# A change to a kernel

A Trainium2 kernel in Tile. Each change is traced through the code before it is run; then its result is given, and at the end why.

## The inputs

From the reference program:

~~~python
D_MODEL = 1024
BATCH = 1
SEQ = 512
DEPTH = 1
PLE_DIM = 256
D_FF = 2816
MLA_HEADS = 8
MLA_NOPE = 64
MLA_ROPE = 32
MLA_QK = MLA_NOPE + MLA_ROPE
MLA_V = 64
MLA_Q_RANK = 256
MLA_KV_RANK = 128
ROPE_THETA = 10000.0
DIFF_HEADS = 4
DIFF_QK = 64
DIFF_V = 2 * DIFF_QK
MIX_WIDTH = MLA_HEADS * MLA_V + DIFF_HEADS * DIFF_V
IN_SIZES = (MLA_Q_RANK, MLA_KV_RANK, MLA_ROPE,
            DIFF_HEADS * 2 * DIFF_QK, DIFF_HEADS * 2 * DIFF_QK, DIFF_HEADS * DIFF_V)
N_IN = sum(IN_SIZES)
IN_OFFSETS = [int(v) for v in np.cumsum(IN_SIZES)[:-1]]
Q_BLOCK = 128
EPS = 1e-6
kernel_name = "hybrid_mla_diffattn_macaron_encoder"
~~~

The reference program's inputs, by name, type and shape:

~~~text
x: float32 [1, 512, 1024]
p: float32 [1, 1, 512, 256]
g_ffn1: float32 [1, 1024]
w_ffn1_gate: float32 [1, 1024, 2816]
w_ffn1_up: float32 [1, 1024, 2816]
w_ffn1_down: float32 [1, 2816, 1024]
g_mix: float32 [1, 1024]
w_in: float32 [1, 1024, 1952]
g_q_lat: float32 [1, 256]
w_q_up: float32 [1, 256, 768]
g_kv_lat: float32 [1, 128]
w_kv_up: float32 [1, 128, 1024]
g_mla_q: float32 [1, 96]
g_mla_k: float32 [1, 96]
g_diff_q: float32 [1, 64]
g_diff_k: float32 [1, 64]
lambda_q1: float32 [1, 64]
lambda_k1: float32 [1, 64]
lambda_q2: float32 [1, 64]
lambda_k2: float32 [1, 64]
g_diff_sub: float32 [1, 128]
w_out: float32 [1, 1024, 1024]
g_ffn2: float32 [1, 1024]
w_ffn2_gate: float32 [1, 1024, 2816]
w_ffn2_up: float32 [1, 1024, 2816]
w_ffn2_down: float32 [1, 2816, 1024]
g_ple_in: float32 [1, 1024]
w_ple_gate: float32 [1, 1024, 1024]
b_ple_gate: float32 [1, 1024]
w_ple_proj: float32 [1, 256, 1024]
g_ple_out: float32 [1, 1024]
~~~

## The kernel

This version passes the check below. Parts that the changes do not touch are left out, as marked.

~~~python
import math
from contextlib import ExitStack
import concourse.bass as bass
import concourse.tile as tile
from concourse import mybir
from concourse._compat import with_exitstack
F32 = mybir.dt.float32
F32R = mybir.dt.float32r
AF = mybir.ActivationFunctionType
ALU = mybir.AluOpType
AX = mybir.AxisListType
P = 128
S = 512
DM = 1024
KT = DM // P
TT = S // P
DFF = 2816
NF = DFF // P
FGROUPS = ((0, 4, True), (4, 6, False), (10, 6, False), (16, 6, False))
RAWS = 3
HS = S // 2
NH = 8
NOPE = 64
ROPE = 32
QK = NOPE + ROPE
DH = 4
EPS = 1e-6
LAMBDA_INIT = 0.8 - 0.6 * math.exp(-0.3 * 0)
BLK = 1024
FILL_PRE = "TTTTTTTTTTTTTKTKTKTTT"
FILL_MID = "TKK"
FILL_STEPS = ("T", "TT", "TT", "TT", "T", "") + ("E", "") * 8
HEADS = "DDMDMDMMMMMM"
GC = {"ffn1": 0, "mix": 8, "ffn2": 16, "ple_in": 24, "ple_out": 32, "b_ple": 40,
      "q_lat": 48, "kv_lat": 50, "sub": 51, "dq": 52, "dk": 53, "mq": 54, "mk": 55}
NGC = 56
CC = {"ident": 0, "dist": 128, "cos": 1024, "sin": 1152, "ones": 1280, "invn": 1281, "epsq": 1284}
NCC = 1286
@with_exitstack
def encoder_layer(ctx, tc, xT, pT, wst, gcols, rows, consts, out):
    nc = tc.nc
    MM = nc.tensor.matmul
    const = ctx.enter_context(tc.tile_pool(name="const", bufs=1))
    sm = ctx.enter_context(tc.tile_pool(name="sm", bufs=4))
    nrm = ctx.enter_context(tc.tile_pool(name="nrm", bufs=1))
    rawp = ctx.enter_context(tc.tile_pool(name="rawp", bufs=RAWS))
    hlp = ctx.enter_context(tc.tile_pool(name="hlp", bufs=3))
    pgp = ctx.enter_context(tc.tile_pool(name="pgp", bufs=27))
    ET = mybir.EngineType
    ctx.enter_context(tc.manual_schedule(engines={ET.PE}))
    IN_ORDER = {ET.PE, ET.DVE, ET.Activation, ET.Pool}
    psp = ctx.enter_context(tc.tile_pool(name="psp", bufs=8, space=bass.MemoryType.PSUM))
    drp = ctx.enter_context(tc.tile_pool(name="drp", bufs=1, space=bass.MemoryType.DRAM))
    scope = {}
    def open_scope(**bufs):
        scope["stack"] = ExitStack()
        for k, n in bufs.items():
            scope[k] = scope["stack"].enter_context(tc.tile_pool(name=k, bufs=n, reuse_waits="tile"))
    def close_scope():
        scope["stack"].close()
    def t2(name, dt=F32):
        return scope["t2p"].tile([P, S], dt, tag="t2", name=name)
    def page(name, shape=(P, 2, S), dt=F32R, pool=None):
        return (pool or pgp).tile(list(shape), dt, tag="pg", name=name)
    def psum(name):
        return psp.tile([P, S], F32, tag="ps", name=name)
    UP = (768, 768, BLK)
    st = {"off": P * sum(UP), "raws": 0, "time": 0.0}
    def split(dst_h, dst_l, src):
        nc.scalar.copy(dst_h, src)
        nc.vector.tensor_sub(dst_l, src, dst_h.bitcast(F32))
    def sub(dst_l, src, dst_h):
        nc.vector.tensor_sub(dst_l, src, dst_h.bitcast(F32))
    def take(n):
        src = wst[st["off"]:st["off"] + P * n].rearrange("(p c) -> p c", p=P)
        st["off"] += P * n
        return src
    def raw_tile(name="raw"):
        return rawp.tile([P, BLK], F32, tag="raw", name=name)
    def hl_tile(which, name="hl", dt=F32R):
        return (hlp if which == 0 else scope["hlq"]).tile([P, 2, BLK], dt, tag="hl", name=name)
    held = [0, 0]
    class Chunk:
        def __init__(self, n, which=0):
            self.n, self.which = n, which
            self.loads = [self.load]
            self.steps = [(0.1, self.cast, 1), (1.2 * n / BLK, self.low, 0)]
        def load(self):
            self.raw = raw_tile()
            nc.sync.dma_start(out=self.raw[:, :self.n], in_=take(self.n))
        def cast(self):
            self.hl = hl_tile(self.which)
            nc.scalar.copy(self.hl[:, 0, :self.n], self.raw[:, :self.n])
        def low(self):
            c = slice(0, self.n)
            sub(self.hl[:, 1, c], self.raw[:, c], self.hl[:, 0, c])
            st["raws"] -= 1
            self.out = self.hl
        def release(self):
            held[self.which] -= 1
    class Unit:
        LO, HI = slice(0, S), slice(S, BLK)
        def __init__(self, which):
            self.which = which
            self.loads = [self.load_b, self.load_a]
            self.steps = [(0.0, self.sums, 0), (0.0, self.cast_a, 1), (1.2, self.cast_b, 1), (1.2, self.low_b, 0),
                          (0.0, self.cast_c, 0), (0.7, self.low_c, 0), (0.0, self.cast_s, 1), (1.2, self.low_s, 0)]
        def load_b(self):
            self.s0, self.s1 = take(BLK), take(BLK)
            self.rb, self.rc = raw_tile("rb"), t2("rc")
            nc.sync.dma_start(out=self.rb, in_=self.s1)
            nc.sync.dma_start(out=self.rc, in_=self.s0[:, self.LO])
        def load_a(self):
            self.ra = raw_tile("ra")
            nc.sync.dma_start(out=self.ra, in_=self.s0)
        def sums(self):
            nc.gpsimd.dma_start(out=self.rb[:, self.LO], in_=self.s1[:, self.HI], accum_op=ALU.add)
            nc.gpsimd.dma_start(out=self.rc, in_=self.s1[:, self.LO], accum_op=ALU.add)
        def cast_a(self):
            self.xa = hl_tile(self.which, "xa")
            nc.scalar.copy(self.xa[:, 0, :], self.ra)
        def cast_b(self):
            self.xb = hl_tile(self.which, "xb")
            nc.scalar.copy(self.xb[:, 0, :], self.rb)
            sub(self.xa[:, 1, :], self.ra, self.xa[:, 0, :])
        def low_b(self):
            ra, LO, HI = self.ra, self.LO, self.HI
            sub(self.xb[:, 1, :], self.rb, self.xb[:, 0, :])
            nc.gpsimd.tensor_add(ra[:, LO], ra[:, LO], self.rb[:, LO])
            nc.gpsimd.tensor_add(ra[:, HI], ra[:, HI], ra[:, LO])
            st["raws"] -= 1
        def cast_c(self):
            self.xc = page("xc")
            nc.scalar.copy(self.xc[:, 0, :], self.rc)
        def low_c(self):
            sub(self.xc[:, 1, :], self.rc, self.xc[:, 0, :])
        def cast_s(self):
            self.xs = hl_tile(self.which, "xs")
            nc.scalar.copy(self.xs[:, 0, :], self.ra)
        def low_s(self):
            sub(self.xs[:, 1, :], self.ra, self.xs[:, 0, :])
            st["raws"] -= 1
            xa, xb, xc, xs = self.xa, self.xb, self.xc, self.xs
            self.out = [(xa, 0), (xa, S), (xb, 0), (xb, S), (xc, 0), (xs, 0), (xs, S)]
        def release(self):
            held[self.which] -= 3
    items = []
    def ffn_items():
        for f0, n, plain in FGROUPS:
            if plain:
                items.extend(Chunk(BLK) for _ in range(2 * n))
            else:
                items.extend(Unit(u % 2) for u in range(n))
            items.extend(Chunk(n * P, 0 if m < KT // 2 else 1) for m in range(KT))
    ffn_items()
    items.extend(Chunk(2 * 416) for _ in range(4))
    items.extend(Chunk(BLK) for _ in range(12))
    items.extend(Chunk(BLK) for _ in range(2))
    items.extend(Chunk(BLK) for _ in range(8))
    ffn_items()
    items.extend(Chunk(BLK) for _ in range(KT))
    loads = [ld for it in items for ld in it.loads]
    loads.reverse()
    items.reverse()
    ready, used = [], []
    def load_ahead():
        while loads and st["raws"] < RAWS:
            st["raws"] += 1
            loads.pop()()
    def advance():
        if not items:
            return False
        it = items[-1]
        cost, fn, tiles = it.steps[0]
        if held[it.which] + tiles > 3:
            return False
        held[it.which] += tiles
        it.steps.pop(0)
        fn()
        st["time"] -= cost
        if not it.steps:
            ready.append(items.pop())
        load_ahead()
        return True
    def slot(us, ahead=3):
        st["time"] = min(st["time"] + us, 1.5)
        load_ahead()
        while st["time"] > 0 and len(ready) < ahead and advance():
            pass
    def nxt(ahead=0):
        if used:
            used.pop().release()
        load_ahead()
        while not ready:
            assert advance()
        it = ready.pop(0)
        used.append(it)
        while len(ready) < ahead and advance():
            pass
        return it.out
    def chunk():
        return nxt(2)
    open_scope(t2p=10, hlq=3)
    in_order = ExitStack()
    in_order.enter_context(tc.manual_schedule(engines=IN_ORDER))
    cst = const.tile([P, NCC], F32, name="cst")
    gc = const.tile([P, NGC], F32, name="gc")
    def pairs(name):
        out_ = []
        for t in range(KT):
            if t % 2 == 0:
                pg_ = page(f"{name}{t}", dt=F32)
            out_.append(pg_[:, t % 2, :])
        return out_
    zero = t2("zero")
    nc.vector.memset(zero[:, :P], 0.0)
    pw = psum("pw")
    for _ in range(10):
        MM(pw[:, :P], lhsT=zero[:, :P], rhs=zero[:, :P], start=True, stop=True)
    warm = const.tile([P, 1], F32, name="warm")
# ... lines 221 to 223 left out
    row = const.tile([P, 320], F32, name="row")
    ident = cst[:, CC["ident"]:CC["ident"] + P]
    ones = cst[:, CC["ones"]:CC["ones"] + 1]
    mhalf = const.tile([P, 64], F32, name="mhalf")
    nc.gpsimd.memset(mhalf, -0.5)
    def g(name, t=0):
        return gc[:, GC[name] + t:GC[name] + t + 1]
    def rsqrt(dst, src):
        n = 1
        for d in src.shape[1:]:
            n *= d
        m = mhalf[:, :n]
        if len(src.shape) == 3:
            m = m.rearrange("p (a b) -> p a b", b=src.shape[2])
        nc.gpsimd.tensor_tensor(out=dst, in0=src, in1=m, op=ALU.pow)
    def rsqrt_act(dst, src):
        nc.scalar.activation(dst, src, AF.Sqrt)
        nc.vector.reciprocal(dst, dst)
        t = sm.tile(list(src.shape), F32, tag="nwt", name="nwt", bufs=2)
        nc.vector.tensor_mul(t, dst, dst)
        nc.vector.tensor_mul(t, t, src)
        nc.vector.tensor_scalar(t, t, -0.5, 1.5, op0=ALU.mult, op1=ALU.add)
        nc.vector.tensor_mul(dst, dst, t)
    def square_sum(acc, src, first, eng=None):
        if first:
            nc.scalar.activation(acc, src, AF.Square)
        else:
            sq = t2("sq")
            nc.scalar.activation(sq, src, AF.Square)
            (eng or nc.gpsimd).tensor_add(acc, acc, sq)
    def bcast_cols(ps, r4):
        for j in range(TT):
            nc.tensor.transpose(out=ps[:, j * P:(j + 1) * P],
                                in_=r4[:, j:j + 1].broadcast_to([P, P]), identity=ident)
    def col_rsqrt(acc, n, cs=None):
        ps = psum("ps_ss")
        for j in range(TT):
            MM(ps[:, j:j + 1], lhsT=acc[:, j * P:(j + 1) * P], rhs=ones, start=True, stop=True)
        v4 = sm.tile([P, TT], F32, tag="v4", name="v4")
        if cs is None:
            nc.vector.tensor_scalar(v4, ps[:, :TT], 1.0 / n, EPS, op0=ALU.mult, op1=ALU.add)
        else:
            nc.vector.scalar_tensor_tensor(out=v4, in0=ps[:, :TT], scalar=1.0 / n, in1=cs,
                                           op0=ALU.mult, op1=ALU.mult)
            nc.vector.tensor_mul(v4, v4, cs)
            nc.vector.tensor_scalar_add(v4, v4, EPS)
        r4 = sm.tile([P, TT], F32, tag="r4", name="r4")
        rsqrt(r4, v4)
        if cs is not None:
            nc.gpsimd.tensor_mul(r4, r4, cs)
        return r4
    def row_bcast(r4, rbc=None):
        ps = psum("ps_bc")
        bcast_cols(ps, r4)
        if rbc is None:
            rbc = nrm.tile([P, S], F32, tag="rbc", name="rbc")
        nc.scalar.copy(rbc, ps)
        return rbc
    class Norm:
        def __init__(self, name, eng=None):
            self.name = name
            self.eng = eng
            self.act = []
            self.acc = nrm.tile([P, S], F32, tag="acc", name="acc")
        def add(self, t, square=True):
            a = page(f"act_{self.name}{t}")
            nc.scalar.activation(a[:, 0, :], h[t], AF.Copy, scale=g(self.name, t))
            nc.vector.scalar_tensor_tensor(out=a[:, 1, :], in0=h[t], scalar=g(self.name, t),
                                           in1=a[:, 0, :].bitcast(F32),
                                           op0=ALU.mult, op1=ALU.subtract)
            self.act.append(a)
            if square:
                self.square(t)
        def square(self, t):
            square_sum(self.acc, h[t], t == 0, self.eng)
    def mm3(ps, wh, wl, ah, al, start, stop, **kw):
        MM(ps, lhsT=wh, rhs=ah, start=start, stop=False, **kw)
        MM(ps, lhsT=wh, rhs=al, start=False, stop=False, **kw)
        MM(ps, lhsT=wl, rhs=ah, start=False, stop=stop, **kw)
    def proj(ps, w, acts, col0=0):
        n = len(acts)
        for k in range(n):
            c = slice((col0 + k) * P, (col0 + k + 1) * P)
            mm3(ps, w[:, 0, c], w[:, 1, c], acts[k][:, 0, :], acts[k][:, 1, :], k == 0, k == n - 1)
    n1 = Norm("ffn1")
    pe_dram = drp.tile([KT, P, S], F32, name="pe_dram")
    rpe = const.tile([P, TT], F32, name="rpe")
    first = []
    for _ in range(2):
        it = items.pop()
        loads.pop()
        it.raw, it.hl, it.src = raw_tile(), hl_tile(0), take(BLK)
        held[0] += 1
        first.append(it)
    def piece(it, a, b):
        nc.scalar.copy(it.hl[:, 0, a:b], it.raw[:, a:b])
        sub(it.hl[:, 1, a:b], it.raw[:, a:b], it.hl[:, 0, a:b])
    half = [(0, S), (S, BLK)]
    nc.scalar.dma_start(out=first[0].raw[:, :S], in_=first[0].src[:, :S])
    nc.scalar.activation(warm, warm, AF.Silu)
    nc.sync.dma_start(out=h[0], in_=xT[0])
    nc.sync.dma_start(out=first[1].raw[:, :S], in_=first[1].src[:, :S])
    for t in range(1, 4):
        nc.sync.dma_start(out=h[t], in_=xT[t])
    for it in first:
        nc.sync.dma_start(out=it.raw[:, S:], in_=it.src[:, S:])
    for t in range(4, KT):
        nc.sync.dma_start(out=h[t], in_=xT[t])
    st["raws"] = 2
    load_ahead()
    piece(first[0], 0, S)
    n1.add(0, False)
# ... lines 336 to 338 left out
    for it in first:
        piece(it, S, BLK)
    st["raws"] = 0
    for t in range(4, KT):
        n1.add(t, False)
    load_ahead()
    nc.sync.dma_start(out=cst, in_=consts)
    nc.sync.dma_start(out=row, in_=rows.partition_broadcast(P))
    early = [psum("ps_g"), psum("ps_u")]
    for k in range(KT):
        c = slice(k * P, (k + 1) * P)
        for ps, it in zip(early, first):
            mm3(ps, it.hl[:, 0, c], it.hl[:, 1, c], n1.act[k][:, 0, :], n1.act[k][:, 1, :], k == 0, k == KT - 1)
    while len(ready) < 1:
        advance()
    for t in range(KT):
        n1.square(t)
        if t == 3:
            slot(3.0)
    held[0] -= 2
    def pe_norm():
        pe_acc = t2("pe_acc")
        for m in range(KT):
            pe = t2("pel")
            nc.gpsimd.dma_start(out=pe, in_=pe_dram[m])
            square_sum(pe_acc, pe, m == 0)
            yield
        r4 = col_rsqrt(pe_acc, DM)
        nc.vector.tensor_copy(out=rpe, in_=r4)
        yield
    class Forms:
        N1, T2, N3, N4 = range(4)
        B11, B21, B22 = (0, 0), (4, 0), (4, HS)
        def __init__(self, name, rbc):
            self.name, self.rbc = name, rbc
            self.sa = [None] * KT
            self.pg = [[None] * 4 for _ in range(2)]
        def build(self, kp):
            def v(t):
                return t.rearrange("p (a b) -> p a b", b=HS)
            def put(i, src):
                pg_ = page(f"fm{i}")
                d = pg_.rearrange("p x (a b) -> p x a b", b=HS)
                split(d[:, 0], d[:, 1], src)
                self.pg[kp][i] = pg_
            y = hl_tile(1, "y", F32)
            ks = (2 * kp, 2 * kp + 1, 2 * kp + 4, 2 * kp + 5)
            for i, k in enumerate(ks):
                nc.vector.scalar_tensor_tensor(out=y[:, i // 2, (i % 2) * S:(i % 2 + 1) * S], in0=h[k],
                                               scalar=g(self.name, k), in1=self.rbc, op0=ALU.mult, op1=ALU.mult)
                yield
            q = [y[:, i].rearrange("p (a b) -> p a b", b=S) for i in range(2)]
            b11, b12 = q[0][:, :, :HS], q[0][:, :, HS:]
            b21, b22 = q[1][:, :, :HS], q[1][:, :, HS:]
            n1, t2_, n3, n4 = [v(t2(f"f{i}")) for i in range(4)]
            nc.gpsimd.tensor_sub(n1, b11, b12)
            nc.gpsimd.tensor_sub(n3, b12, b22)
            for i, k in enumerate(ks):
                self.sa[k] = page(f"sa{k}")
                split(self.sa[k][:, 0, :], self.sa[k][:, 1, :], y[:, i // 2, (i % 2) * S:(i % 2 + 1) * S])
                yield
            nc.vector.tensor_add(t2_, b22, n1)
            put(self.N1, n1)
            yield
            nc.vector.tensor_sub(n4, b21, t2_)
            put(self.T2, t2_)
            yield
            put(self.N3, n3)
            yield
            put(self.N4, n4)
            yield
        def at(self, i, k):
            if isinstance(i, tuple):
                c = slice(i[1], i[1] + HS)
                pg_ = self.sa[i[0] + k]
            else:
                c = slice((k % 2) * HS, (k % 2 + 1) * HS)
                pg_ = self.pg[k // 2][i]
            return pg_[:, 0, c], pg_[:, 1, c]
    MUL = 12 * 0.12
    def seven(forms, after=None):
        F_ = Forms
        A11, A12, S1, A22, S3, S2, S4 = nxt()
        r1, r2, r3 = psum("r1"), psum("r2"), psum("r3")
        q1, q2, q3 = t2("q1"), t2("q2"), t2("q3")
        lo, hi = slice(0, HS), slice(HS, S)
        def mul(r, left, i, start):
            x, c0 = left
            for k in range(4):
                c = slice(c0 + k * P, c0 + (k + 1) * P)
                bh, bl = forms.at(i, k)
                mm3(r[:, lo], x[:, 0, c], x[:, 1, c], bh, bl, start and k == 0, k == 3, skip_group_check=True)
        mul(r2, S2, F_.T2, True)
        slot(MUL)
        mul(r1, A11, F_.B11, True)
        nc.scalar.copy(q1[:, lo], r1[:, lo])
        nc.vector.tensor_sub(q1[:, hi], q1[:, lo], r2[:, lo])
        slot(MUL - 0.42)
        mul(r3, S1, F_.N1, True)
        nc.vector.tensor_add(q2[:, lo], r3[:, lo], q1[:, lo])
        slot(MUL - 0.42)
        mul(r2, S3, F_.N3, False)
        nc.vector.tensor_sub(q3[:, hi], r2[:, lo], q2[:, lo])
        slot(MUL - 0.42)
        mul(r1, A12, F_.B21, False)
        after(0, r1[:, lo])
        mul(r3, S4, F_.B22, False)
        nc.vector.tensor_add(q2[:, hi], r3[:, lo], q1[:, hi])
        after(1, q2[:, hi])
        mul(r2, A22, F_.N4, False)
        nc.vector.tensor_sub(q3[:, lo], r2[:, lo], q1[:, lo])
        after(2, q3)
    def ffn(norm, after, side=None, early=None):
        st_ = {}
        def put_ht(v, hts):
            ht = page("ht")
            split(ht[:, 0, :], ht[:, 1, :], v)
            hts.append(ht)
        def evac(psg, psu, hts):
            rbc = st_["rbc"]
            a = t2("a")
            nc.vector.tensor_mul(a, psg, rbc)
            nc.scalar.activation(a, a, AF.Silu)
            v = t2("v")
            nc.vector.tensor_mul(v, psu, rbc)
            nc.vector.tensor_mul(v, a, v)
            put_ht(v, hts)
        def pair(hts):
            a0 = t2("a0")
            box = {}
            def gate(i, c):
                if i < 2:
                    nc.scalar.activation(a0[:, i * HS:(i + 1) * HS], c, AF.Silu)
                    slot(MUL - 0.42 * i)
                else:
                    nc.scalar.activation(c, c, AF.Silu)
                    box["a1"] = c
                    slot(MUL - 0.42)
            def up(i, c):
                if i < 2:
                    nc.vector.tensor_mul(a0[:, i * HS:(i + 1) * HS], c, a0[:, i * HS:(i + 1) * HS])
                    slot(MUL - 0.42 * (i + 1))
                else:
                    nc.vector.tensor_mul(c, c, box["a1"])
                    put_ht(a0, hts)
                    put_ht(c, hts)
                    slot(MUL - 2.5)
            seven(forms, gate)
            seven(forms, up)
        forms = builder = None
        def build(n):
            for _ in range(n):
                if builder is not None:
                    next(builder, None)
        for gi, (f0, n, plain) in enumerate(FGROUPS):
            hts = []
            if plain:
                late = []
                for f in range(n):
                    if f == 0 and early is not None:
                        psg, psu = early
                    else:
                        psg = psum("ps_g")
                        proj(psg, nxt(), norm.act)
                        slot(5.4)
                        if f == 1:
                            st_["r4"] = col_rsqrt(norm.acc, DM)
                        build(2)
                        psu = psum("ps_u")
                        proj(psu, nxt(), norm.act)
                        slot(3.5)
                    late.append((psg, psu, hts))
                    if f == 1:
# ... lines 512 to 514 left out
                    if f > 0:
# ... lines 516 to 518 left out
                        build(3)
            else:
                build(99)
                for f in range(0, n, 2):
                    pair(hts)
            for m in range(KT):
                ps = psum("ps_d")
                proj(ps, nxt(), hts)
                nc.vector.scalar_tensor_tensor(out=h[m], in0=ps, scalar=0.5, in1=h[m],
                                               op0=ALU.mult, op1=ALU.add)
                last = gi == len(FGROUPS) - 1
                if last:
                    after(m)
                elif side is not None and gi > 0:
                    next(side, None)
                slot(0.68 * n - (1.5 if last else 0.75))
                build(2)
    nmix = Norm("mix")
    h_dram = drp.tile([KT, P, S], F32, name="h_dram")
    def after1(m):
        nmix.add(m)
        nc.scalar.dma_start(out=h_dram[m], in_=h[m])
    ffn(n1, after1, early=early)
    in_order.close()
    close_scope()
    open_scope(t2p=16, pgx=3)
    deferred = []
    def later(n, fn):
        deferred.append([n, fn])
    def tick():
        for d in deferred:
            d[0] -= 1
        for d in [d for d in deferred if d[0] <= 0]:
            deferred.remove(d)
            d[1]()
    def in_cols(ncol, evac):
        pss = [psum("ps_in") for tt in range(TT)]
        for kk in range(KT // 2):
            w = chunk()
            for tt in range(TT):
# ... lines 559 to 567 left out
                tick()
                yield 1.3
    lraw, lraw_pg = [], []
    segs = ((0, 256), (256, 384), (384, 416))
    lss = sm.tile([P, TT, 3], F32, tag="lss", name="lss", bufs=1)
    lr = sm.tile([P, TT, 3], F32, tag="lr", name="lr", bufs=1)
    invn = cst[:, CC["invn"]:CC["invn"] + 3]
    def evac_c0(tt, ps):
# ... lines 576 to 579 left out
        lraw.append(lr_)
        junk = t2("junk")
        nc.scalar.activation(junk[:, :416], lr_[:, :416], AF.Square)
        for i, (a, b) in enumerate(segs):
# ... lines 584 to 588 left out
    gcm = const.tile([P, 4], F32, name="gcm")
# ... lines 590 to 593 left out
    nc.vector.tensor_scalar_mul(gcm[:, 2:3], g("dq"), -64 ** -0.5)
    nc.vector.tensor_scalar_mul(gcm[:, 3:4], g("sub"), 1.0 - LAMBDA_INIT)
    trig = const.tile([P, 4, TT, ROPE], F32, name="trig")
    HR = ROPE // 2
    nc.vector.tensor_scalar_mul(row[:, :ROPE], row[:, :ROPE], 2.0 ** -0.5)
    for i in range(2):
        def gr(lo, hi):
            return row[:, i * ROPE + lo:i * ROPE + hi].unsqueeze(1).broadcast_to([P, TT, hi - lo])
        cosv = cst[:, CC["cos"]:CC["cos"] + TT * ROPE].rearrange("p (t r) -> p t r", r=ROPE)
        sinv = cst[:, CC["sin"]:CC["sin"] + TT * ROPE].rearrange("p (t r) -> p t r", r=ROPE)
        nc.gpsimd.tensor_mul(trig[:, 2 * i], cosv, gr(0, ROPE))
        nc.gpsimd.tensor_mul(trig[:, 2 * i + 1, :, :HR], sinv[:, :, :HR], gr(HR, ROPE))
        nc.gpsimd.tensor_mul(trig[:, 2 * i + 1, :, HR:], sinv[:, :, HR:], gr(0, HR))
    lam = const.tile([P, 4], F32, name="lam")
    lt = const.tile([P, 64], F32, name="lt")
# ... lines 609 to 611 left out
    def split_scaled(dst_h, dst_l, ps, col):
        nc.scalar.activation(dst_h, ps, AF.Copy, scale=col)
        nc.vector.scalar_tensor_tensor(out=dst_l, in0=ps, scalar=col, in1=dst_h.bitcast(F32),
                                       op0=ALU.mult, op1=ALU.subtract)
    def scale_rows(dst, src, col):
        nc.gpsimd.tensor_scalar(dst, src, col, 1.0, op0=ALU.mult, op1=ALU.mult)
    qnat, knat, vm = [], [], []
    kTs = []
    def rope(dst, src, ti, tt, nh):
        tmp = sm.tile([P, NH, ROPE], F32, tag="rtmp", name="rtmp", bufs=1)
        def tb(i, lo, hi):
            return trig[:, i, tt, lo:hi].unsqueeze(1).broadcast_to([P, nh, hi - lo])
        nc.vector.tensor_mul(tmp[:, :nh, :HR], src[:, :, HR:], tb(2 * ti + 1, 0, HR))
        nc.vector.tensor_mul(tmp[:, :nh, HR:], src[:, :, :HR], tb(2 * ti + 1, HR, ROPE))
        nc.vector.tensor_mul(dst, src, tb(2 * ti, 0, ROPE))
        nc.vector.tensor_add(dst, dst, tmp[:, :nh, :])
    mla = {}
    def prep():
        up, off = [], 0
        for i, n in enumerate(UP):
            raw = raw_tile("upraw")
            nc.sync.dma_start(out=raw[:, :n], in_=wst[off:off + P * n].rearrange("(p c) -> p c", p=P))
            off += P * n
            uh, ul = page(f"uph{i}", (P, BLK), pool=scope["pgx"]), page(f"upl{i}", (P, BLK))
            split(uh[:, :n], ul[:, :n], raw[:, :n])
            up.append((uh, ul))
        yield 8
        latT = [page(f"latT{i}") for i in range(3)]
        for i in (0, 1, 2):
            ps = psum(f"lat{i}")
            c = slice(i * P, (i + 1) * P)
            for tt in range(TT):
                nc.vector.tensor_scalar_mul(lraw[tt][:, c], lraw[tt][:, c], lr[:, tt, i // 2:i // 2 + 1])
                nc.tensor.transpose(out=ps[:, tt * P:(tt + 1) * P], in_=lraw[tt][:, c], identity=ident)
            split_scaled(latT[i][:, 0, :], latT[i][:, 1, :], ps, g("q_lat", i) if i < 2 else g("kv_lat"))
        kr = sm.tile([P, TT, ROPE], F32, tag="kr", name="kr", bufs=1)
        krr = sm.tile([P, TT, ROPE], F32, tag="krr", name="krr", bufs=1)
        for tt in range(TT):
            nc.vector.tensor_scalar_mul(kr[:, tt, :], lraw[tt][:, 384:416], lr[:, tt, 2:3])
            rope(krr[:, tt:tt + 1, :], kr[:, tt:tt + 1, :], 1, tt, 1)
        yield 3
        for tt in range(TT):
            tk = slice(tt * P, (tt + 1) * P)
            qn = page(f"qnat{tt}", (P, NH, QK), F32)
            qs = sm.tile([P, NH, 2], F32, tag="qs", name="qs")
            for i in range(2):
# ... lines 658 to 663 left out
                q3 = qn[:, hs, :]
                nc.scalar.copy(q3, ps[:, :384].rearrange("p (h d) -> p h d", d=QK))
                sq = t2("sqq")
                s3 = sq[:, :384].rearrange("p (h d) -> p h d", d=QK)
                nc.scalar.activation(s3, q3, AF.Square, scale=0.125)
# ... lines 669 to 672 left out
            qr = sm.tile([P, NH, 2], F32, tag="qr", name="qr")
            rsqrt_act(qr, qs)
            qnat.append(qn)
            def norm_q(qn=qn, qr=qr, tt=tt):
                qro = sm.tile([P, NH, ROPE], F32, tag="qro", name="qro", bufs=1)
                nc.vector.tensor_mul(qn[:, :, :NOPE], qn[:, :, :NOPE], qr[:, :, 0:1].broadcast_to([P, NH, NOPE]))
                nc.vector.tensor_mul(qro, qn[:, :, NOPE:], qr[:, :, 1:2].broadcast_to([P, NH, ROPE]))
                rope(qn[:, :, NOPE:], qro, 0, tt, NH)
            later(3, norm_q)
            yield 3
        mla["latk"], mla["up"], mla["krr"] = latT[2], up[2], krr
    def prep_kv():
        lk, (uh, ul), krr = mla["latk"], mla["up"], mla["krr"]
        for tt in range(TT):
# ... lines 687 to 693 left out
            kn = kpg[:, tt % 2, :]
            nc.scalar.copy(kn, kv[0])
            sq = t2("sqk")
            nc.scalar.activation(sq, kn, AF.Square, scale=0.125)
            ks = sm.tile([P, NH], F32, tag="ks", name="ks")
            nc.vector.tensor_reduce(out=ks, in_=sq.rearrange("p (h d) -> p h d", d=NOPE), op=ALU.add, axis=AX.X)
            nc.vector.tensor_scalar_add(ks, ks, EPS)
            kq = sm.tile([P, NH], F32, tag="kq", name="kq")
            (rsqrt if tt == TT - 1 else rsqrt_act)(kq, ks)
            kn3 = kn.rearrange("p (h d) -> p h d", d=NOPE)
            knat.append(kn)
            def norm_k(kn3=kn3, kq=kq):
                nc.vector.tensor_mul(kn3, kn3, kq.unsqueeze(2).broadcast_to([P, NH, NOPE]))
            later(2, norm_k)
            vt = page(f"vm{tt}", (P, NH, 2, NOPE), F32R)
            vps = kv[1].rearrange("p (h d) -> p h d", d=NOPE)
            nc.scalar.copy(vt[:, :, 0, :], vps)
            nc.vector.tensor_sub(vt[:, :, 1, :], vps, vt[:, :, 0, :].bitcast(F32))
            vm.append(vt)
            tick()
            yield 1.3
        ps = psum("ps_kr")
        for tt in range(TT):
            nc.tensor.transpose(out=ps[:ROPE, tt * P:(tt + 1) * P], in_=krr[:, tt, :], identity=ident)
        kTs.extend(page(f"kT{i}") for i in range(4))
        k0 = kTs[0]
        split(k0[NOPE:QK, 0, :], k0[NOPE:QK, 1, :], ps[:ROPE, :])
        for kT in kTs[1:]:
            nc.gpsimd.dma_start(out=kT[NOPE:QK], in_=k0[NOPE:QK])
        yield 0.4
    dnat = [[], []]
    dss = [sm.tile([P, TT, 8], F32, tag=f"dss{i}", name=f"dss{i}", bufs=1) for i in range(2)]
    vd, vd_pg = [], []
    def evac_qk(which, pages, tt, ps):
        dn = pages[tt // 2][:, tt % 2, :]
        nc.scalar.activation(dn, ps, AF.Copy, scale=r4[:, tt:tt + 1])
        sq = t2("sqd")
        nc.scalar.activation(sq, dn, AF.Square, scale=0.125)
        ds_ = dss[which]
# ... lines 733 to 735 left out
        if tt == TT - 1:
            nc.vector.tensor_scalar_add(ds_, ds_, EPS)
            dr = sm.tile([P, TT, 8], F32, tag="dr", name="dr", bufs=2)
            rsqrt_act(dr, ds_)
            def norm():
                for t in range(TT):
                    d3 = dnat[which][t].rearrange("p (h d) -> p h d", d=64)
                    nc.vector.tensor_mul(d3, d3, dr[:, t, :].unsqueeze(2).broadcast_to([P, 8, 64]))
            later(6, norm)
    def evac_v(tt, ps):
        if tt % 2 == 0:
            vd_pg.append(page(f"vd{tt}", dt=F32))
        v_ = vd_pg[-1][:, tt % 2, :]
        nc.scalar.activation(v_, ps, AF.Copy, scale=r4[:, tt:tt + 1])
        vd.append(v_)
    def cols():
        for which in range(2):
            pages = [page(f"dn{which}{j}", dt=F32) for j in range(2)]
            yield from in_cols(S, lambda tt, ps: evac_qk(which, pages, tt, ps))
        yield from in_cols(S, evac_v)
    for ci, _ in enumerate(in_cols(416, evac_c0)):
        if ci == 5:
            r4 = col_rsqrt(nmix.acc, DM)
    def embed():
        pa = []
        for k in range(2):
            pt_ = t2("pT")
            nc.sync.dma_start(out=pt_, in_=pT[k])
            ah, al = t2("pTh", F32R), t2("pTl", F32R)
            split(ah, al, pt_)
            pa.append((ah, al))
        for m in range(KT):
            if m % 4 == 0:
                w = chunk()
            ps = psum("ps_pe")
            for k in range(2):
                c = slice(((m % 4) * 2 + k) * P, ((m % 4) * 2 + k + 1) * P)
                mm3(ps, w[:, 0, c], w[:, 1, c], pa[k][0], pa[k][1], k == 0, k == 1)
            pe = t2("pe")
            nc.vector.tensor_copy(out=pe, in_=ps)
            nc.gpsimd.dma_start(out=pe_dram[m], in_=pe)
            yield
    side = cols()
    emb = embed()
    for n in prep():
        for _ in range(n):
            next(side)
    kvs = prep_kv()
    work = {"T": side, "K": kvs, "E": emb}
    def run(seq):
        for c in seq:
            next(work[c], None)
    run(FILL_PRE)
    oT, oD = [None] * 4, [None] * 4
    opair = {}
    dist = cst[:, CC["dist"]:CC["dist"] + 896]
    class Mla:
        def __init__(self, hd):
            self.hd = hd
        def a(self):
# ... lines 796 to 812 left out
            self.sums = sm.tile([P, TT], F32, tag="sums", name="sums")
            self.nmx = sm.tile([P, TT], F32, tag="nmx", name="nmx")
        def b(self, qt):
            tk = slice(qt * P, (qt + 1) * P)
            ps = psum("ps_s")
            mm3(ps, self.qT[:QK, 0, tk], self.qT[:QK, 1, tk], self.kT[:QK, 0, :], self.kT[:QK, 1, :], True, True)
            nc.vector.tensor_reduce(out=self.nmx[:, qt:qt + 1], in_=ps, op=ALU.max, axis=AX.X, negate=True)
            pr = t2("pr")
            nc.scalar.activation(pr, ps, AF.Exp, bias=self.nmx[:, qt:qt + 1], accum_out=self.sums[:, qt:qt + 1])
            rs = sm.tile([P, 1], F32, tag="rs", name="rs")
            nc.vector.reciprocal(rs, self.sums[:, qt:qt + 1])
            scale_rows(pr, pr, rs)
            self.prs.append(pr)
        def av(self, kt):
            if kt == 0:
                self.po = psum("ps_o")
            wv = vm[kt][:, self.hd, :, :].rearrange("p a d -> p (a d)")
            pt = self.pt[kt]
            MM(self.po, lhsT=wv, rhs=pt[:, 0, :], start=(kt == 0), stop=False)
            MM(self.po, lhsT=wv, rhs=pt[:, 1, :], start=False, stop=(kt == TT - 1))
        def d(self):
            half, pr = self.hd % 2, self.hd // 2
            if half == 0:
                opair[pr] = t2("opair")
            oc = opair[pr]
            lo = t2("olo")
            nc.scalar.copy(lo[:64, :], self.po[64:, :])
            nc.vector.tensor_add(oc[64 * half:64 * half + 64, :], self.po[:64, :], lo[:64, :])
            if half:
                oT[pr] = page(f"oT{pr}")
                if pr < 3:
                    nc.gpsimd.tensor_copy(out=oT[pr][:, 0, :], in_=oc)
                    nc.gpsimd.tensor_sub(oT[pr][:, 1, :], oc, oT[pr][:, 0, :].bitcast(F32))
                else:
                    split(oT[pr][:, 0, :], oT[pr][:, 1, :], oc)
        def d1(self):
            pass
        def d2(self):
            pass
    class Diff:
        def __init__(self, hd):
            self.hd = hd
        def a(self):
            hd = self.hd
            self.bias = page("bias", (P, 896), F32)
            nc.gpsimd.tensor_scalar(self.bias, dist, 2.0 ** (-8.0 * (hd + 1) / DH), 1.0,
                                    op0=ALU.mult, op1=ALU.mult)
            qk = []
# ... lines 861 to 870 left out
            self.sums = sm.tile([P, TT, 2], F32, tag="dsum", name="dsum", bufs=5)
        def b(self, qt):
            tk = slice(qt * P, (qt + 1) * P)
            w0 = 384 - 128 * qt
            pp = []
            sums = self.sums[:, qt, :]
            mx = sm.tile([P, 2], F32, tag="dmx", name="dmx")
            pds = [psum("ps_ds0"), psum("ps_ds1")]
# ... lines 879 to 883 left out
            for mp in range(2):
                pr = t2("dpr")
                nc.vector.tensor_tensor_reduce(out=pr, in0=pds[mp], in1=self.bias[:, w0:w0 + S], op0=ALU.add,
                                               op1=ALU.min, scale=1.0, scalar=3.0e38, accum_out=mx[:, mp:mp + 1])
                pp.append(pr)
            for mp in range(2):
                nc.scalar.activation(pp[mp], pp[mp], AF.Exp, bias=mx[:, mp:mp + 1], scale=-1.0, accum_out=sums[:, mp:mp + 1])
            if self.hd == 0 and qt == 0:
                nc.scalar.activation(lam[:, 0:2], lam[:, 0:2], AF.Exp)
                nc.vector.tensor_sub(lam[:, 2:3], lam[:, 1:2], lam[:, 0:1])
                nc.vector.tensor_scalar_add(lam[:, 3:4], lam[:, 2:3], -LAMBDA_INIT)
            rs = sm.tile([P, 1], F32, tag="drs", name="drs")
            nc.vector.reciprocal(rs, sums[:, 1:2])
            nc.vector.tensor_scalar(rs, rs, lam[:, 3:4], sums[:, 0:1], op0=ALU.mult, op1=ALU.mult)
            if qt < TT - 1:
                scale_rows(pp[1], pp[1], rs)
                nc.gpsimd.tensor_add(pp[0], pp[0], pp[1])
            else:
                nc.vector.scalar_tensor_tensor(out=pp[0], in0=pp[1], scalar=rs, in1=pp[0],
                                               op0=ALU.mult, op1=ALU.add)
            self.prs.append(pp[0])
        def av(self, kt):
            if kt == 0:
                self.po = psum("ps_do")
            c = slice(self.hd * P, (self.hd + 1) * P)
            pt = self.pt[kt]
            MM(self.po, lhsT=vd[kt][:, c], rhs=pt, start=(kt == 0), stop=(kt == TT - 1))
        def d(self):
            ou = t2("ou")
            nc.scalar.copy(ou, self.po)
            sq = t2("sqo")
            nc.scalar.activation(sq, ou, AF.Square)
            self.ou, self.sq = ou, sq
        def d1(self):
            cs = sm.tile([P, TT], F32, tag="dcs", name="dcs")
            nc.vector.reciprocal(cs, self.sums[:, :, 0])
            self.ro = col_rsqrt(self.sq, P, cs)
        def d2(self):
            ou, ro = self.ou, self.ro
            psb = psum("ps_ob")
            bcast_cols(psb, ro)
            nc.vector.scalar_tensor_tensor(out=ou, in0=psb, scalar=gcm[:, 3:4], in1=ou, op0=ALU.mult, op1=ALU.mult)
            o = page(f"oD{self.hd}")
            split(o[:, 0, :], o[:, 1, :], ou)
            oD[self.hd] = o
    def trans(u, kt):
# ... lines 930 to 935 left out
        if isinstance(u, Diff):
            if kt % 2 == 0:
                u.ptd = page("ptd", dt=F32)
            pt = u.ptd[:, kt % 2, :]
            nc.scalar.copy(pt, ps)
        else:
            pt = page("pt")
            split(pt[:, 0, :], pt[:, 1, :], ps)
        u.pt.append(pt)
    def out_half(acts, after):
        for m in range(KT):
# ... lines 947 to 949 left out
            for k in range(4):
                c = slice(((m % 2) * 4 + k) * P, ((m % 2) * 4 + k + 1) * P)
                mm3(ps, w[:, 0, c], w[:, 1, c], acts[k][:, 0, :], acts[k][:, 1, :], k == 0, k == 3)
                if k == 3:
                    nc.vector.tensor_add(h[m], h[m], ps)
                    if after is not None:
                        after(m)
                yield 0.65
    counts = {"D": 0, "M": 0}
    units = []
    for c in HEADS:
        units.append((Diff if c == "D" else Mla)(counts[c]))
        counts[c] += 1
    lastd = HEADS.rindex("D")
    NU = len(units)
    wout = None
    credit = 0
    units[0].a()
    run(FILL_MID)
    for s_ in range(4 * NU + 14):
        u, i = divmod(s_, 4)
        if i == 1 and u + 1 < NU:
            units[u + 1].a()
        if s_ == 4 * lastd + 14:
            h = pairs("hb")
            for m in range(KT):
                nc.sync.dma_start(out=h[m], in_=h_dram[m])
        if u < NU:
            units[u].b(i)
        if s_ < len(FILL_STEPS) and FILL_STEPS[s_]:
            run(FILL_STEPS[s_])
        elif deferred:
            tick()
        v, j = divmod(s_ - 6, 4)
# ... lines 984 to 990 left out
        v, j = divmod(s_ - 13, 4)
        if 0 <= v < NU and j == 0:
            units[v].d1()
        v, j = divmod(s_ - 17, 4)
        if 0 <= v < NU and j == 0:
            units[v].d2()
            if v == lastd:
                wout = out_half(oD, None)
        if wout is not None:
            credit += 0.6 if s_ < 4 * NU else 1.0
            while credit > 0:
                credit -= next(wout, 1e9)
    for _ in wout:
        pass
    n2 = Norm("ffn2")
    for _ in out_half(oT, n2.add):
        pass
    close_scope()
    open_scope(t2p=10, hlq=3)
# ... lines 1010 to 1023 left out
    def evac_gate(m, ps, c=slice(0, S)):
        a = t2("ga")
        nc.vector.tensor_mul(a[:, c], ps[:, c], rbc[:, c])
        nc.scalar.activation(a[:, c], a[:, c], AF.Sigmoid, bias=g("b_ple", m))
        nc.vector.tensor_mul(a[:, c], a[:, c], pe2[m][:, c])
        nc.vector.tensor_add(a[:, c], a[:, c], h[m][:, c])
        nc.sync.dma_start(out=out[m, :, c], in_=a[:, c])
# ... lines 1031 to 1053 left out
    def a(n):
        return np.ascontiguousarray(inp[n]).astype(np.float32, copy=False)
    def blocks(w):
        r, c = w.shape
        return w.reshape(r // P, P, c // P, P)
    parts = [a("w_q_up")[0], a("w_kv_up")[0].reshape(P, NH, 2, NOPE).transpose(0, 2, 1, 3)]
    def ffn(n):
        wg, wu = blocks(a(f"w_{n}_gate")[0]), blocks(a(f"w_{n}_up")[0])
        wd = blocks(a(f"w_{n}_down")[0])
        for f0, k, plain in FGROUPS:
            if plain:
                for f in range(f0, f0 + k):
                    parts.append(wg[:, :, f].transpose(1, 0, 2))
                    parts.append(wu[:, :, f].transpose(1, 0, 2))
            else:
                for f in range(f0, f0 + k, 2):
                    for w in (wg, wu):
                        parts.extend(w[:, :, f + i].transpose(1, 0, 2) for i in range(2))
            for m in range(KT):
                parts.append(wd[f0:f0 + k, :, m].transpose(1, 0, 2))
    ffn("ffn1")
    wi = a("w_in")[0].reshape(KT, P, 1952)
    for lo, hi in ((0, 416), (416, 928), (928, 1440), (1440, 1952)):
# ... lines 1077 to 1099 left out
        cols.append(np.concatenate([a(n), a(n)], axis=1))
# ... lines 1101 to 1120 left out
_INS = ["xT", "pT", "wst", "gcols", "rows", "consts"]
_OUTS = [((KT, P, S), "float32")]
def kernel(**inputs):
# ... lines 1124 to 1131 left out
    for name in _INS:
        a = packed[name]
        arrays[f"in_{name}_dram"] = a
        args.append(nc.dram_tensor(f"in_{name}_dram", a.shape, _mybir.dt.from_np(a.dtype), kind="ExternalInput").ap())
    for i, (shape, dtype) in enumerate(_OUTS):
        dt = _mybir.dt.from_np(_np.dtype(dtype))
        args.append(nc.dram_tensor(f"out_{i}_dram", shape, dt, kind="ExternalOutput").ap())
# ... lines 1139 to 1144 left out
~~~

## The check

Each version is built for the chip and then run in the instruction-level simulator with its race detector on. The run must end, and the outputs must be finite and agree with the reference within bounds. A version can fail by a data race, a semaphore race, a deadlock, NaN or inf, wrong values, a read of memory that it has not written, or a refusal by the build. The simulator fills memory that was never written with NaN and refuses most reads of bytes that still belong to an earlier tile. Tile gives a tile its slot at its first write; tiles of one tag take their slots in the order in which the code first writes them, while other ready work may be reordered; a deadlock over slots is found when the kernel is built.

## Change 1, to the kernel above

~~~diff
--- before.py
+++ after.py
@@ -29,7 +29,7 @@
 BLK = 1024
 FILL_PRE = "TTTTTTTTTTTTTKTKTKTTT"
 FILL_MID = "TKK"
-FILL_STEPS = ("T", "TT", "TT", "TT", "T", "") + ("E", "") * 8
+FILL_STEPS = ("T", "TTE", "TT", "TT", "T", "") + ("E", "") * 8
 HEADS = "DDMDMDMMMMMM"
 GC = {"ffn1": 0, "mix": 8, "ffn2": 16, "ple_in": 24, "ple_out": 32, "b_ple": 40,
       "q_lat": 48, "kv_lat": 50, "sub": 51, "dq": 52, "dk": 53, "mq": 54, "mk": 55}
@@ -103,8 +103,10 @@
         def __init__(self, which):
             self.which = which
             self.loads = [self.load_b, self.load_a]
-            self.steps = [(0.0, self.sums, 0), (0.0, self.cast_a, 1), (1.2, self.cast_b, 1), (1.2, self.low_b, 0),
-                          (0.0, self.cast_c, 0), (0.7, self.low_c, 0), (0.0, self.cast_s, 1), (1.2, self.low_s, 0)]
+            self.steps = [(0.0, self.sums, 0), (0.1, self.cast_a, 1), (0.1, self.cast_b, 1), (1.2, self.low_a, 0),
+                          (1.2, self.low_b, 0), (0.1, self.cast_c, 0), (0.7, self.low_c, 0),
+                          (0.1, self.cast_s0, 1), (0.7, self.low_s0, 0), (0.1, self.cast_s1, 0),
+                          (0.7, self.low_s1, 0)]
         def load_b(self):
             self.s0, self.s1 = take(BLK), take(BLK)
             self.rb, self.rc = raw_tile("rb"), t2("rc")
@@ -122,6 +124,7 @@
         def cast_b(self):
             self.xb = hl_tile(self.which, "xb")
             nc.scalar.copy(self.xb[:, 0, :], self.rb)
+        def low_a(self):
             sub(self.xa[:, 1, :], self.ra, self.xa[:, 0, :])
         def low_b(self):
             ra, LO, HI = self.ra, self.LO, self.HI
@@ -134,11 +137,15 @@
             nc.scalar.copy(self.xc[:, 0, :], self.rc)
         def low_c(self):
             sub(self.xc[:, 1, :], self.rc, self.xc[:, 0, :])
-        def cast_s(self):
+        def cast_s0(self):
             self.xs = hl_tile(self.which, "xs")
-            nc.scalar.copy(self.xs[:, 0, :], self.ra)
-        def low_s(self):
-            sub(self.xs[:, 1, :], self.ra, self.xs[:, 0, :])
+            nc.scalar.copy(self.xs[:, 0, self.LO], self.ra[:, self.LO])
+        def low_s0(self):
+            sub(self.xs[:, 1, self.LO], self.ra[:, self.LO], self.xs[:, 0, self.LO])
+        def cast_s1(self):
+            nc.scalar.copy(self.xs[:, 0, self.HI], self.ra[:, self.HI])
+        def low_s1(self):
+            sub(self.xs[:, 1, self.HI], self.ra[:, self.HI], self.xs[:, 0, self.HI])
             st["raws"] -= 1
             xa, xb, xc, xs = self.xa, self.xb, self.xc, self.xs
             self.out = [(xa, 0), (xa, S), (xb, 0), (xb, S), (xc, 0), (xs, 0), (xs, S)]
@@ -150,8 +157,8 @@
             if plain:
                 items.extend(Chunk(BLK) for _ in range(2 * n))
             else:
-                items.extend(Unit(u % 2) for u in range(n))
-            items.extend(Chunk(n * P, 0 if m < KT // 2 else 1) for m in range(KT))
+                items.extend(Unit(1 - u % 2) for u in range(n))
+            items.extend(Chunk(n * P, 1 if m < KT // 2 and not plain else 0) for m in range(KT))
     ffn_items()
     items.extend(Chunk(2 * 416) for _ in range(4))
     items.extend(Chunk(BLK) for _ in range(12))
@@ -182,11 +189,15 @@
             ready.append(items.pop())
         load_ahead()
         return True
-    def slot(us, ahead=3):
-        st["time"] = min(st["time"] + us, 1.5)
+    def slot(us):
+        st["time"] = us
         load_ahead()
-        while st["time"] > 0 and len(ready) < ahead and advance():
+        while st["time"] > 0 and advance():
             pass
+    def steps(n):
+        load_ahead()
+        for _ in range(n):
+            advance()
     def nxt(ahead=0):
         if used:
             used.pop().release()
@@ -354,14 +365,17 @@
     for t in range(KT):
         n1.square(t)
         if t == 3:
-            slot(3.0)
+            steps(2)
     held[0] -= 2
     def pe_norm():
         pe_acc = t2("pe_acc")
-        for m in range(KT):
-            pe = t2("pel")
-            nc.gpsimd.dma_start(out=pe, in_=pe_dram[m])
-            square_sum(pe_acc, pe, m == 0)
+        pes = []
+        for m in range(KT + 2):
+            if m < KT:
+                pes.append(t2("pel"))
+                nc.sync.dma_start(out=pes[m], in_=pe_dram[m])
+            if m >= 2:
+                square_sum(pe_acc, pes[m - 2], m == 2)
             yield
         r4 = col_rsqrt(pe_acc, DM)
         nc.vector.tensor_copy(out=rpe, in_=r4)
@@ -381,6 +395,7 @@
                 d = pg_.rearrange("p x (a b) -> p x a b", b=HS)
                 split(d[:, 0], d[:, 1], src)
                 self.pg[kp][i] = pg_
+            held[1] += 1
             y = hl_tile(1, "y", F32)
             ks = (2 * kp, 2 * kp + 1, 2 * kp + 4, 2 * kp + 5)
             for i, k in enumerate(ks):
@@ -406,6 +421,7 @@
             put(self.N3, n3)
             yield
             put(self.N4, n4)
+            held[1] -= 1
             yield
         def at(self, i, k):
             if isinstance(i, tuple):
@@ -415,7 +431,6 @@
                 c = slice((k % 2) * HS, (k % 2 + 1) * HS)
                 pg_ = self.pg[k // 2][i]
             return pg_[:, 0, c], pg_[:, 1, c]
-    MUL = 12 * 0.12
     def seven(forms, after=None):
         F_ = Forms
         A11, A12, S1, A22, S3, S2, S4 = nxt()
@@ -429,25 +444,29 @@
                 bh, bl = forms.at(i, k)
                 mm3(r[:, lo], x[:, 0, c], x[:, 1, c], bh, bl, start and k == 0, k == 3, skip_group_check=True)
         mul(r2, S2, F_.T2, True)
-        slot(MUL)
+        nc.scalar.copy(q2[:, hi], r2[:, lo])
+        steps(1)
         mul(r1, A11, F_.B11, True)
         nc.scalar.copy(q1[:, lo], r1[:, lo])
-        nc.vector.tensor_sub(q1[:, hi], q1[:, lo], r2[:, lo])
-        slot(MUL - 0.42)
+        steps(2)
         mul(r3, S1, F_.N1, True)
         nc.vector.tensor_add(q2[:, lo], r3[:, lo], q1[:, lo])
-        slot(MUL - 0.42)
+        steps(2)
         mul(r2, S3, F_.N3, False)
         nc.vector.tensor_sub(q3[:, hi], r2[:, lo], q2[:, lo])
-        slot(MUL - 0.42)
+        nc.vector.tensor_sub(q1[:, hi], q1[:, lo], q2[:, hi])
+        steps(1)
         mul(r1, A12, F_.B21, False)
         after(0, r1[:, lo])
+        steps(1)
         mul(r3, S4, F_.B22, False)
         nc.vector.tensor_add(q2[:, hi], r3[:, lo], q1[:, hi])
         after(1, q2[:, hi])
+        steps(2)
         mul(r2, A22, F_.N4, False)
         nc.vector.tensor_sub(q3[:, lo], r2[:, lo], q1[:, lo])
         after(2, q3)
+        steps(2)
     def ffn(norm, after, side=None, early=None):
         st_ = {}
         def put_ht(v, hts):
@@ -469,20 +488,16 @@
             def gate(i, c):
                 if i < 2:
                     nc.scalar.activation(a0[:, i * HS:(i + 1) * HS], c, AF.Silu)
-                    slot(MUL - 0.42 * i)
                 else:
                     nc.scalar.activation(c, c, AF.Silu)
                     box["a1"] = c
-                    slot(MUL - 0.42)
             def up(i, c):
                 if i < 2:
                     nc.vector.tensor_mul(a0[:, i * HS:(i + 1) * HS], c, a0[:, i * HS:(i + 1) * HS])
-                    slot(MUL - 0.42 * (i + 1))
                 else:
                     nc.vector.tensor_mul(c, c, box["a1"])
                     put_ht(a0, hts)
                     put_ht(c, hts)
-                    slot(MUL - 2.5)
             seven(forms, gate)
             seven(forms, up)
         forms = builder = None
@@ -764,6 +779,7 @@
             ah, al = t2("pTh", F32R), t2("pTl", F32R)
             split(ah, al, pt_)
             pa.append((ah, al))
+        yield
         for m in range(KT):
             if m % 4 == 0:
                 w = chunk()
~~~

### Trace

1. The hunks, in order.
- `FILL_STEPS[1]` "TT" becomes "TTE": one extra `next(emb)` at `s_ = 1`.
- `Unit.steps` grows from 8 to 11; tile counts are still 1+1+1.
- `low_a` is split off `cast_b` (`xa[:,1]`, `ra`).
- `cast_s`/`low_s` are split into LO and HI halves of `xs`.
- Pool choice: `Unit(1 - u % 2)`; down chunks go to `hlq` for m<4 in non-plain groups, otherwise `hlp`.
- `slot` loses the `ahead` cap and the carried time; `steps(n)` is new.
- `slot(3.0)` becomes `steps(2)`.
- `pe_norm` loads on `nc.sync` two trips ahead and has 11 yields instead of 9.
- `held[1] += 1` and `-= 1` bracket the `y` tile in `Forms.build`.
- `MUL` is removed; `seven` copies `r2` into `q2[:, hi]`, moves the `q1[:, hi]` subtraction and calls `steps`.
- The `slot` calls in `gate`/`up` are removed.
- `embed` gains a `yield` after the `pT` splits.

2. Order inside `Unit`. `low_a` reads `ra` before `low_b` adds into it, as the list order gives. `cast_s0`/`low_s0` write `xs[:, 0:2, LO]` and `cast_s1`/`low_s1` write HI, so both halves are covered before `self.out` is set. `raws` drops once in `low_b` and once in `low_s1`, matching two loads.

3. Arithmetic in `seven`. `q2[:, hi]` holds P2 from `r2`, copied by ScalarE before `mul(r2, S3, ..., False)` accumulates. Tile orders the PSUM read before that write. `q1[:, hi] = q1[:, lo] - q2[:, hi]` = P1 − P2, the old value. `q2[:, hi]` is overwritten only later by `tensor_add(q2[:, hi], r3, q1[:, hi])`. The first writes of the t2 tag are now q2, q1, q3. No `start` flag moved, and r1, r2, r3 are separate tiles. The values are unchanged.

4. `embed` count. It needs 9 calls: the `pT` part plus m=0..7. The calls are one at `s_=1` and eight "E" at s_=6..20, total 9. `w = chunk()` for m=0 still falls at s_=6, after the T steps, so the weight order holds. Four `pTh`/`pTl` tiles live from s_=1 instead of s_=6, in a 16-slot t2 pool. At s_=1 two `prs` and a few `sq`/`dpr` are live, so there is room as far as the printed lines go.

5. `pe_norm` count. `next(side)` runs for gi>0 and not last, that is gi=1,2, 16 calls, against the 11 needed. Live t2 tiles: `pe_acc`, 3 `pel`, `sq`, one `rc`, and hts sit in pages. That is below 10. The caller (lines 1010 to 1023) is left out.

6. Does `hlq` (3 slots) overflow when `y` is taken? `held[1] += 1` is not checked against 3. Group 0's chunks all use `hlp` now, so only Unit 0 (which=1) competes. The builder is created in lines 512 to 518, which are left out; the count below uses only the printed `build` calls.
- One `build(kp)` has 12 yields.
- If the builder starts at f=1: `build(3)` at f=1 gives 3, f=2 gives 2+3 (8), f=3 gives 2+3 (13).
- Call 12 releases kp=0, and call 13 takes the `y` of kp=1.
- The down loop adds `build(2)` per m: 15, 17, 19, 21, 23, and call 24 (`put(N4)`, `held[1] -= 1`) after `slot` at m=5.
- The last read of `y` is `tensor_sub(n4, b21, t2_)` at call 22.

7. How far the prefetch runs in that down loop. `slot(0.68*4 - 0.75)` gives 1.97. A 512-column chunk costs 0.1 + 0.6. The advance is bounded by `held[0] <= 3`, meaning the used chunk plus two ahead. At m=5 chunks 6 and 7 can be finished, and the head becomes Unit 0. At slot m=5: chunk 7 costs 0.7, then `sums` 0, `cast_a` (held[1] 1→2), `cast_b` (→3), `low_a` 1.2, and time runs out. `xa` and `xb` fill two slots and `y` the third. `cast_s0` is refused while held[1] is 3 and passes after the release. With `y` taken before any Unit tile, the count and the slots agree. If `y` came later than Unit 0's third tile, the slot would wait on `seven`, which needs the forms. By step 6, `y` is taken during the plain loop, before Unit 0 can reach the head.

8. Units in sequence. The pools are 1,0,1,0,1,0.
- U0 is in use (held[1]=3) while U1 advances 11 steps inside `seven`: 1+2+2+1+1+2+2 = 11. It needs held[0] free, and chunk 7 was released at `nxt()`.
- After U1 completes nothing remains of the 11 steps. If U1 was already partly done, the surplus reaches U2's `sums`, then `cast_a` is refused at held[1]=3.
- During U5 (which 0), chunks m0..2 fill `hlq` (6 steps) and m3 blocks.
- In the down loop, m4..7 use `hlp` and the next Unit 0 uses `hlq`, which is free after m3 is released at `nxt` m=4.
- A slot is reused only after `release`, that is after its readers were issued, so in-order engines see no cycle here.

9. Raw slots. `RAWS` = 3 and a Unit takes two loads. `load_b` of U(n+1) is issued after `low_b` of U(n), and `load_a` when a further slot frees. At `sums`, U(n)'s `low_s1` has run `load_ahead`, so `rb`, `ra` are loaded and a third load, `load_b` of U(n+2), takes `rb` and a t2 `rc`. Up to two or three `rc` tiles are live.

10. t2 pressure (10 slots) in the up `seven`. Live tiles: `a0`, the gate's q3, q1, q2, q3, and 2 to 3 `rc`, at most 8. `pe_acc` is released after 11 calls, which is m=2 of gi=2, where the old code released it at m=0 of gi=2. During gi=2's pairs, 8 calls have run: m=0..7 done, `pes[6]` and `pes[7]` are loaded and unread, and `pe_acc` is live. That makes 3 extra tiles where the old code held 1. The total is 5 + 3 + rc.
- In the up `seven` for U1, U2 is being prepared: its `rc` is live until `low_c` (step 7).
- `low_b` (step 5, after `mul(r3, S1)`) frees a raw slot. At that point raws were rb2, ra2, rb3, so `rc3` was already issued, and the freed slot goes to `load_a` of U3.
- q3's first write follows step 5, when rc2 and rc3 are both live: a0, gate q3, q2, q1, rc2, rc3, pe_acc, pes6, pes7 make 9, and q3 makes 10. It fits exactly.
- After `low_s1` (step 11, end of `seven`) `rc4` is issued, with rc2 gone and the q tiles, `a0` finished.
- In the gate `seven`, `a0` is first written after q3: q2, q1, q3, a0, two rc and 3 extra make 9.

11. End of ffn1. Without the `ahead` cap, `slot` can prefetch the `w_in` chunks (which 0), up to held[0]=3. `hlp` and `rawp` outlive `close_scope`. The `hlq` chunks m<4 are consumed before it. The `take` order is unchanged.

12. Weighing. No certain fault was found. The riskiest points are the t2 pool in ffn2's third group, which reaches exactly 10 of 10 with `pes[6]`, `pes[7]` held and is closed by the `st["raws"] < RAWS` bound on `rc`, and the unchecked `y` slot, which rests partly on left-out lines. A t2 tile in unseen lines would turn the first into a slot deadlock. The forecast is a pass, with deadlock as the main alternative.

Verdict before the run: it passes the check (chance of passing: 57 in 100).

### Result

The version deadlocked.

~~~text
DeadlockException: Deadlock detected!
Tile q3_8191 (needed by I-8257, InstTensorTensor from kernel.py::456) is waiting for a slot of tag 't2' of pool 't2p' (bufs=10); all of that tag's slots are held by a0_8076, pe_acc_7833, pel_8019, pel_8058, q1_8189, q2_8190, q3_8082, rc_7996, rc_8070, rc_8240.
Tile rb_8239 (needed by I-8241, InstDMACopy from kernel.py::113) is waiting for a slot of tag 'raw' of pool 'rawp' (bufs=3); all of that tag's slots are held by ra_8032, ra_8127, rb_8069.
If the tiles on a line above must be live at the same time, raise bufs= for their tag or give some of them another tag.
  line 1155, in kernel: with _tile.TileContext(nc) as tc:
~~~

## Trying a fix

Step 10 lists these tiles but allows two `rc`; the message holds three. U2's `rc_7996` is freed by `low_c`, traced after `q3_8191`'s first write. U3 owns `rc_8070`. U2's `low_b` issues U4's load: `rb_8239` waits on `rawp`, while `rc_8240` already takes the tenth t2 slot. By step 9, `low_b` should issue `ra`, so the counter is one low. The start shows why: `st["raws"] = 2` and `load_ahead()` issue one counted load, then `st["raws"] = 0` forgets it although its chunk is uncast. The next `load_ahead()` issues three more, so four raw tiles are outstanding from then on. The slip is older, but `pe_norm`'s two waiting `pel` tiles made it fatal. A repair can count that load: subtract only the two pieced tiles. This keeps the lookahead and bounds every later `rc`. No other printed reset has this slip.

~~~diff
--- before.py
+++ after.py
@@ -350,5 +350,5 @@
     for it in first:
         piece(it, S, BLK)
-    st["raws"] = 0
+    st["raws"] -= 2
     for t in range(4, KT):
         n1.add(t, False)
~~~

Casts and subtractions keep their order; only loads issue one raw release later. U2's `low_b` then issues U3's `ra`, and `rc` for U4 follows `low_s1`, after `q3` is written. Nine t2 tiles plus `q3` make ten of ten, and the next pair peaks equally. A Unit at the head still has both loads inside three raws. The risk is that no slot is spare, so a miscounted step or a left-out t2 tile would block again. A pass is more likely. Chance of passing: 80 in 100.

The patched version passed the check.

The pass confirms that counting the forgotten load removes the stall; it shows that the `y` tile does not block in this schedule, but no check of its count was added and, by the count above, no t2 slot is spare. The patched version was not run on a chip. The patch cures the fault and keeps all of change 1, giving up one load of run-ahead. Trimming `pe_norm`'s lookahead was another place. "By step 9, `low_b` should issue `ra`" is wrong: step 10 says so, and step 9 names `load_b`.

## Why change 1 failed

By the check, a tag's tiles are first written in code order, and Tile releases a slot only after every access to its tile. `q3` is the eleventh t2 tile that must be live at once, and it comes after U4's `rc`. `low_c`, which would free U2's `rc`, likely waits behind `q3`'s subtraction on VectorE; whether VectorE keeps the code order in this phase rests on lines that are left out. The `raw` line follows from this stall. The kernel before the change had the same counter offset, but held only `pe_acc` there, two tiles fewer. The cycle is real and stops the build.

On a chip. The build stops while the instructions are being ordered, so no program exists and nothing reaches a chip.

The trace in hindsight. Step 10 found the right pool, group and tile, but counted one `rc` short: "the freed slot goes to `load_a` of U3" and "q3 makes 10. It fits exactly." It took `RAWS` = 3 as the number of loads ahead without following `st["raws"]` from its start. Step 9's "`load_b` of U(n+1) is issued after `low_b` of U(n)" is false too: that `low_b` issues `load_b` of U(n+2), and a true limit of three makes it `load_a` of U(n+1). Its "a third load" at `sums` is also one short for the failing version, where four are outstanding. Step 10's "After `low_s1` ... `rc4` is issued" is false for the failing version for the same reason, and step 12's bound `st["raws"] < RAWS` is one looser there than assumed. The patched version makes the limit three, so step 10's ten of ten is then the count that applies. Step 5's "16 calls, against the 11 needed" is true, and step 10 saw that they straddle the pairs; but step 5's "one `rc`" is short, since four Unit loads ahead always include two `load_b`. The unchecked `y` slot, the second risk named, stays in the patched version.

To carry over. When a change leaves extra tiles of a tag live across a phase and the count comes near `bufs`, recount the prefetched tiles by following the prefetch counter from its first assignment through every reset, since its nominal limit may not equal the loads issued.
